# A change to a kernel

A Trainium2 kernel in raw Bass. Each change is traced through the code before it is run; then its result is given, and at the end why.

## The inputs

From the reference program:

~~~python
D_MODEL = 1024
BATCH = 1
SEQ = 256
DEPTH = 2
N_A = DEPTH // 2
N_B = DEPTH - N_A
POOL_WINDOWS = (2, 4, 8, 16)
POOL_GROUP = D_MODEL // len(POOL_WINDOWS)
N_HEADS = 16
HEAD_DIM = 64
N_KV_GROUPS = 4
HEADS_PER_GROUP = N_HEADS // N_KV_GROUPS
CMP_STRIDE = 16
CMP_LEN = 2 * CMP_STRIDE
CMP_HIDDEN = 128
SLC_BLOCK = 64
N_SELECT = 16
WINDOW = 512
Q_BLOCK = 64
N_BRANCH = 3
ROPE_THETA = 500000.0
ROT_DIM = HEAD_DIM // 4
D_FF = 2816
CONV_W = 3
PLE_DIM = 256
EPS = 1e-6
NEG = -1e30
FORCE_SCORE = 1e4
GRID_W = 64
CTX_LEN = 256
N_MOD = 6
SSD_HEADS = 16
SSD_HEAD_DIM = 64
SSD_INNER = SSD_HEADS * SSD_HEAD_DIM
SSD_GROUPS = 4
SSD_STATE = 128
SSD_CONV = 5
SSD_CHUNK = 128
SSD_BC = SSD_GROUPS * SSD_STATE
SSD_CONV_DIM = SSD_INNER + 2 * SSD_BC
SSD_STATE_COLS = SSD_CONV_DIM + 2 * SSD_HEADS
CF_CH = 1024
CF_KERNEL = 31
AB_IN = SSD_INNER + SSD_STATE_COLS + 2 * CF_CH
AB_OUT = SSD_INNER + CF_CH
HG_HEADS = 8
HG_DK = 128
HG_DV = D_MODEL // HG_HEADS
HG_KEY = HG_HEADS * HG_DK
def setup_inputs(seed=0):
    out = dict(first_inputs(seed))
    for name, value in second_inputs(seed + 1).items():
        if name != "x":
            out[name + "_2"] = value
    return out
def setup_inputs(seed=0):
    import zlib
    import numpy as np
    out = dict(_drawn_inputs(seed))
    spreads = {}
    factors = {'cmp_pos_k': 4.206,
     'cf_dw_b_2': 3.074,
     'cf_ln_b_2': 3.688,
     'hg_lb_2': 19.452,
     'norm_kv': 2.987,
     'ssd_conv_b_2': 3.086}
    for name, (base, spread) in spreads.items():
        noise = np.random.default_rng([zlib.crc32(name.encode()), seed]).standard_normal(out[name].shape)
        drawn = base * np.exp(spread * noise) if base else spread * noise
        out[name] = jnp.asarray(drawn.astype(out[name].dtype))
    for name, factor in factors.items():
        out[name] = (out[name] * factor).astype(out[name].dtype)
    return out
~~~

## The kernel

This version passes the check below. Parts that the changes do not touch are left out, as marked.

~~~python
from contextlib import ExitStack, contextmanager
import numpy as np
import concourse.bass as bass
from concourse import mybir
F32 = mybir.dt.float32
F32R = mybir.dt.float32r
BF16 = mybir.dt.bfloat16
I32 = mybir.dt.int32
U32 = mybir.dt.uint32
ALU = mybir.AluOpType
ACT = mybir.ActivationFunctionType
AX = mybir.AxisListType
P = 128
# ... lines 14 to 16 left out
T2 = 2 * T
EPS = 1e-6
NEG = -1e30
# ... lines 20 to 23 left out
HEADS, HD, GROUPS = 16, 64, 4
# ... lines 25 to 33 left out
def stage_semaphores(nc, stage, *names):
    sems = [nc.alloc_semaphore(f"{stage}_{n}") for n in names]
    yield sems
    nc.clear_and_free_semaphores(sems)
    nc.all_engine_barrier(sem_only=True)
# ... lines 39 to 44 left out
        self.ps = ctx.enter_context(nc.psum_tensor("ps", [P, 8, 512], F32))
# ... lines 46 to 55 left out
    def refill(self, sp, first, count, used, per=1, mult=1, base=0):
        count = max(0, min(count, self.n_slots - RING - first))
# ... lines 58 to 72 left out
        at = n % RING
# ... lines 74 to 78 left out
    squared, summed, rooted, _ = sems
# ... lines 80 to 84 left out
    squared, summed, _, _ = sems
    for t in range(KD):
        pe.wait_ge(squared, t + 1)
        mm = pe.matmul(k.ps[:, NORM_BANK, 0:n], k.ones[:, :], k.sq[:, t, 0:n], start=(t == 0), stop=(t == KD - 1))
    mm.then_inc(summed, 1)
def norm_vector(k, dve, sems, x, h, gain, n):
    _, _, rooted, normed = sems
# ... lines 92 to 99 left out
    k.ones = k.sb("ones", [P, P])
    k.ident = k.sb("ident", [P, P])
# ... lines 102 to 108 left out
        def _(sp):
            for to, of in loads:
                sp.dma_start(to, of).then_inc(loaded, 16)
            k.prefill(sp)
            sp.wait_ge(loaded, 16 * len(loads))
        @block.gpsimd
        def _(pool):
            pool.memset(k.ones[:, :], 1.0)
            pool.memset(k.eps[:, :], EPS)
            pool.memset(k.ident[:, :], 0.0).then_inc(cleared, 1)
            pool.wait_ge(cleared, 1)
            pool.affine_select(out=k.ident[:, :], in_=k.ident[:, :], compare_op=ALU.not_equal, fill=1.0,
                               base=0, pattern=[[-1, P]], channel_multiplier=1)
# ... lines 122 to 134 left out
            def _(sp):
                sp.dma_start(rcount[:, :, :], rcount_in).then_inc(loaded, 16)
                k.refill(sp, first, 2, mixed, mult=4)
            @block.scalar
            def _(act):
                norm_scalar(k, act, norm, x, T)
# ... lines 141 to 196 left out
        with stage_semaphores(nc, name, *NORM_SEMS, "rounded", "h_split", "used", "w_rounded", "w_split", "based", "conved", "gated",
                              "made", "hid_rounded", "hidden", "summed_down") as sems, \
# ... lines 199 to 202 left out
            def _(sp):
                k.refill(sp, first, 2 * (KF + DOWN_PAIRS), w_split, per=2)
            def matmul(pe, out, q, half, t, xt, start, stop):
                w = (w_hi[:, q % WB, half, t, :], w_lo[:, q % WB, half, t, :])
                return product_of_parts(pe, out, w, xt, start, stop)
# ... lines 208 to 314 left out
            def _(sp):
                sp.dma_start(pt[:, :, :], p_in).then_inc(loaded, 16)
                k.refill(sp, proj_slots, 2, projected, mult=4)
                k.refill(sp, gate_slots, KD, product)
# ... lines 319 to 348 left out
            def _(dve):
                norm_vector(k, dve, norm, x, k.h[:, :, 0:T], gain, T)
                for m in range(KD):
                    dve.wait_ge(gated, m + 1)
                    dve.wait_ge(kept, m + 1)
                    dve.tensor_tensor(proj[:, m, :], proj[:, m, :], gate[:, m % 2, :], ALU.mult).then_inc(applied, 1)
                    dve.drain()
                    dve.tensor_tensor(x[:, m, :], x[:, m, :], proj[:, m, :], ALU.add)
# ... lines 357 to 433 left out
                def _(sp):
                    for to, of in ((posf[:, :], pos), (small[:, :], cmp_small_in), (masks[:, :], masks_in),
                                   (gate_w[:, :, :], gate_w_in)):
                        sp.dma_start(to, of).then_inc(loaded, 16)
                    sp.wait_ge(norm[1], 1)
                    sp.dma_start(w1[:, :, :, :], cmp_w1_in).then_inc(w1_loaded, 16)
                    k.refill(sp, first, NK + NV + PAIRS, used)
                @block.gpsimd
                def _(pool):
                    pool.memset(vc[:, :, :], 0.0)
                    pool.memset(sc[:, :, :, :], 0.0)
                    pool.tensor_copy(ident_b[:, :], k.ident[:, :])
                    pool.wait_ge(loaded, 16 * LOADS)
                    pool.tensor_copy(mask_b[:, :], masks[:, 0:P])
                    pool.tensor_copy(cmask_b[:, :, :].rearrange("p q c -> p (q c)"), masks[:, P:P + 2 * NCMP])
                    pool.drain()
                    pool.sem_inc(cleared, 1)
# ... lines 451 to 807 left out
def linear_residual(k, name, first, inp, n, x, x_cols, modulated):
    nc = k.nc
    cond, bias, mods, weights, gains = modulated
    BANKS, MOD_BANK, TURN_BANK = 6, 6, 7
    with nc.sbuf_tensor(f"{name}_cond", [P, KD, MOD_CG], F32) as padded, nc.sbuf_tensor(f"{name}_rows", [P, MOD_RUN], F32) as rows, \
            stage_semaphores(nc, name, "product", "added", "mod_ready", "mod_used", "mod_taken", "mod_turned") as sems, \
            nc.Block(name=name, no_gpsimd_drain=True) as block:
        product, added, mod_ready, mod_used, mod_taken, mod_turned = sems
        PER = 1 + MOD_PER
        @block.sync
        def _(sp):
            for m in range(KD):
                for i in range(PER):
                    at = first + m * PER + i
                    if i < 2:
                        sp.wait_ge(mod_used if i else product, m + 1)
                    sp.dma_start(k.ring[:, at % RING], k.weights[at + RING]).then_inc(k.landed[at % RING], 16)
        @block.scalar
        def _(act):
            act.activation(padded[:, :, 0:2], cond, ACT.Silu).then_inc(mod_ready, 1)
            act.wait_ge(mod_used, KD)
            act.copy(rows[:, :], k.ps[:, MOD_BANK, :]).then_inc(mod_taken, 1)
# ... lines 830 to 846 left out
        def _(dve):
            dve.memset(padded[:, :, 2:], 0.0).then_inc(mod_ready, 1)
            for m in range(KD):
                dve.wait_ge(product, m + 1)
                dve.tensor_tensor(x[:, m, x_cols], k.ps[:, m % BANKS, 0:n], x[:, m, x_cols], ALU.add).then_inc(added, 1)
            dve.wait_ge(mod_turned, 1)
            mod_keep(k, dve, 0, TURN_BANK, bias, mods, weights, gains)
# ... lines 854 to 888 left out
    at = {}
    def put(name, arr):
        at[name] = (sum(c.shape[1] for c in cl), arr.shape[1])
# ... lines 892 to 911 left out
def first_block_shape_constants():
# ... lines 913 to 917 left out
    rope = np.zeros((P, 3 + P), np.float32)
# ... lines 919 to 938 left out
TT = T2 // P
SH, SP_, SG, SN = 16, 64, 4, 128
SREP = SH // SG
XBC = (SH * SP_ + 2 * SG * SN) // P
XS_TILES = SH * SP_ // P
SCONV, CFK = 5, 31
GRID = 64
ROWS = T // GRID
GH, GC = 8, 64
# ... lines 948 to 954 stand in the diff
def final_norm(k, x, gain, name):
    nc = k.nc
    with stage_semaphores(nc, name, *NORM_SEMS) as norm, nc.Block(name=name, no_gpsimd_drain=True) as block:
        @block.scalar
        def _(act):
            norm_scalar(k, act, norm, x, T)
        @block.tensor
        def _(pe):
            norm_tensor(k, pe, norm, T)
        @block.vector
        def _(dve):
            norm_vector(k, dve, norm, x, x, gain, T)
MOD_CG, MOD_RUN = 32, 512
# ... lines 968 to 974 left out
        at = j * MOD_RUN
        if at % D == 0:
            of = w(at // D)
        mm = pe.matmul(k.ps[j * MOD_CG:(j + 1) * MOD_CG, bank, :], padded[:, t, :], of[:, at % D:at % D + MOD_RUN],
                       start=(t == 0), stop=(t == KD - 1))
# ... lines 980 to 982 left out
        mm = pe.transpose(k.ps[:, bank, q * P:(q + 1) * P], rows[:, q * P:(q + 1) * P], k.ident[:, :])
# ... lines 984 to 988 left out
        of = k.ps[:, bank, q * P:(q + 1) * P].rearrange("p (j r) -> p j r", r=MOD_CG)[:, :, 0:2]
        b = bias[:, layer * N_MOD * KD:(layer + 1) * N_MOD * KD][:, tiles].unsqueeze(2).broadcast_to([P, P // MOD_CG, 2])
        last = dve.tensor_tensor(mods[:, layer, tiles, :], of, b, ALU.add)
    for which, scale in ((0, 1), (1, 4)):
# ... lines 993 to 1021 left out
    of = ap[:, t, j * T:(j + 1) * T]
    return of.rearrange("p (w r) -> p r w", r=ROWS) if by_column and j else of
def token_order(k, t, j, by_column):
    of = k.h[:, t, j * T:(j + 1) * T]
# ... lines 1026 to 1032 left out
def mod_norm_high(k, act, shift, made, h_hi, rounded, by_column=False):
    for t in range(KD):
        for j in range(SEGS):
            act.wait_ge(made, t * SEGS + j + 1)
            act.activation(segment(h_hi, t, j, by_column), token_order(k, t, j, by_column), ACT.Identity,
                           bias=shift[:, t, j:j + 1]).then_inc(rounded, 1)
def mod_norm_split(k, dve, norm, x, gain, shift, made, rounded, h_hi, h_lo, h_split, by_column=False):
# ... lines 1040 to 1042 left out
    for t in range(KD + 1):
        if t < KD:
            for j in range(SEGS):
                own = slice(j * T, (j + 1) * T)
# ... lines 1047 to 1054 left out
def cf_order():
    return [CFK // 2] + [j for j in range(CFK) if j != CFK // 2]
def tap_parts(of, to, j):
    s = j - CFK // 2
    lo, hi = max(0, -s), max(0, s)
    for rows in (1, ROWS):
        w = T // rows
        part = slice(0, T) if rows == 1 else slice(T, T2)
        yield (to[:, part].rearrange("p (r w) -> p r w", r=rows)[:, :, lo:w - hi],
               of[:, part].rearrange("p (r w) -> p r w", r=rows)[:, :, lo + s:w - hi + s])
def even_in(k, x, col, gain, shift, zs, xbc, dt, late_u, cond, padded, mod_bias, mods, weights, gains):
# ... lines 1066 to 1077 left out
    ftaps = col("cf_taps").rearrange("p (t j) -> p t j", j=CFK + 1)
    u, cf = k.sq, k.h
    keep = zs[:, KD - 2:, :]
    with ExitStack() as local:
# ... lines 1082 to 1088 left out
        scaled = (k.root, k.rstd)
        with stage_semaphores(nc, "even_in", *NORM_SEMS, "made", "rounded", "h_split", "used", "w_rounded", "w_split",
                              "gated", "freed", "based", "conved", "u_made", "dt_across", "dt_shifted", "dt_product",
                              "tap_scaled", "tap_added", "mod_used", "mod_taken", "mod_turned", "mod_kept", "mod_ready") as sems, \
                nc.Block(name="even_in", no_gpsimd_drain=True) as block:
            norm, (made, rounded, h_split, used, w_rounded, w_split, gated, freed, based, conved, u_made, dt_across, dt_shifted, dt_product,
                   tap_scaled, tap_added, mod_used, mod_taken, mod_turned, mod_kept, mod_ready) = sems[:4], sems[4:]
# ... lines 1096 to 1102 stand in the diff
            def whole(step, after):
                ends = first_mod + [MOD_LATE * KD]
                return [p for p in range(MOD_LATE) if 0 <= step - after < NM and ends[step - after] < (p + 1) * KD <= ends[step - after + 1]]
            @block.sync
# ... lines 1107 to 1249 left out
            def _(dve):
# ... lines 1251 to 1284 left out
                def step_logs():
                    dve.wait_ge(dt_product, 1)
                    bias = col("dt_bias").unsqueeze(1).broadcast_to([P, TT, 32])
# ... lines 1288 to 1313 left out
                for m in range(XBC):
# ... lines 1315 to 1330 left out
                    dve.sem_inc(freed, 1)
                    take_taps(share - share // 2)
def ssd(k, col, tri, dt, late_u, zs, xbc):
    nc = k.nc
    spare = k.sq[:, :, :].rearrange("p a b -> p (a b)")
    b_tok = spare[:, 0:TT * SG * SN].rearrange("p (t f) -> p t f", t=TT)
    states = spare[:, TT * SG * SN:].rearrange("p (d f) -> p d f", d=2)
    y = xbc[:, 0:XS_TILES, :]
    bf, cf_ = xbc[:, XS_TILES:XS_TILES + SG, :], xbc[:, XS_TILES + SG:, :]
    GW = SREP * SP_
    cf, ftaps = k.h, col("cf_taps").rearrange("p (t j) -> p t j", j=CFK + 1)
# ... lines 1342 to 1350 stand in the diff
            return act.activation(cf[:, m, :], of, ACT.Identity, scale=ftaps[:, m, j:j + 1], bias=ftaps[:, m, CFK:CFK + 1])
# ... lines 1352 to 1358 stand in the diff
        def sb(name, shape, dtype=F32):
            return local.enter_context(nc.sbuf_tensor(name, shape, dtype))
        xs_tok = sb("xs_tok", [P, TT, SH * SP_])
        la = sb("la", [P, TT, 2, SH])
        never = sb("never", [P, 2, P], BF16)
        ident_b = sb("ident_half", [P, P], BF16)
        acum = sb("acum", [P, TT, 2, SH])
        aneg = sb("aneg", [P, 2 * SH])
        nacum = sb("nacum", [P, TT, 2, SH])
        to_end = sb("to_end", [P, TT, 2, SH])
        cdec = sb("cdec", [P, TT, 2, SH])
        pick_head = sb("pick_head", [P, 2, SH], F32R)
# ... lines 1371 to 1508 stand in the diff
                        pe.matmul(k.ps[:, u % 2, h * P:(h + 1) * P], pick, ac_t[:, c, :], start=False, stop=True, skip_group_check=True)
                        if s:
                            pe.matmul(k.ps[:, 2 + u % 2, h * P:(h + 1) * P], pick, ac_t[:, c, :], start=True, stop=True)
                    if u >= 2:
                        pe.wait_ge(mixed, u - 1)
                    pe.matmul(k.ps[:, 4 + u % 2, 0:P], bf[:, g, c * P:(c + 1) * P], cf_[:, g, c * P:(c + 1) * P],
                              start=True, stop=True).then_inc(rows, 1)
                def back(u):
# ... lines 1517 to 1528 left out
                    if s:
                        pe.wait_ge(added, u - 2 * SG + 1)
                        for h in range(SREP):
                            hh = g * SREP + h
                            pe.matmul(places(h), states[:, d, hh * SP_:(hh + 1) * SP_], ce[:, u % 2, h, :],
                                      start=False, stop=True, skip_group_check=True)
# ... lines 1535 to 1562 stand in the diff
                        pool.wait_ge(summed, (i - 1) * SG)
                    pool.wait_ge(xdt_made, i + 1)
                    pool.tensor_tensor(heads(xw[:, i % 2, :]), heads(xdt[:, i % 2, :]),
                                       to_end[:, c, d, :].unsqueeze(2).broadcast_to([P, SH, SP_]), ALU.mult).then_inc(xw_made, 1)
                def fade(u):
                    s, d, c, g = units[u]
                    pool.wait_ge(summed, u + 1)
# ... lines 1570 to 1585 stand in the diff
                    s, d, c, _ = units[i * SG]
                    if i >= 2:
                        dve.wait_ge(summed, (i - 1) * SG)
                    dve.tensor_tensor(heads(xdt[:, i % 2, :]), heads(xs_tok[:, c, :]),
                                      dt4[:, c, d, :].unsqueeze(2).broadcast_to([P, SH, SP_]), ALU.mult).then_inc(xdt_made, 1)
                def front(u):
                    s, d, c, g = units[u]
                    dve.wait_ge(expd, u + 1)
                    if s:
                        dve.tensor_tensor(ce[:, u % 2], ce[:, u % 2], cf_[:, g, c * P:(c + 1) * P].unsqueeze(1).broadcast_to([P, SREP, P]),
                                          ALU.mult)
                    dve.tensor_tensor(seg[:, u % 2], seg[:, u % 2],
                                      k.ps[:, 4 + u % 2, 0:P].unsqueeze(1).broadcast_to([P, SREP, P]), ALU.mult).then_inc(mixed, 1)
# ... lines 1599 to 1606 stand in the diff
                    elif s < TT - 1:
                        dve.wait_ge(faded, u - 2 * SG + 1)
                        ad = dve.tensor_tensor(st, st, k.ps[:, 6 + u % 2, GW:2 * GW], ALU.add)
                    ad.then_inc(added, 1)
                def gate(u):
# ... lines 1612 to 1620 stand in the diff
                        back(u - 1)
                        if u - 1 >= NU - SG:
                            dve.drain()
# ... lines 1624 to 1647 left out
            def _(sp):
                sp.dma_start(late[0], late[1]).then_inc(late_landed, 16)
                k.refill(sp, first, NS, w_split, mult=2)
                sp.wait_ge(late_landed, 16)
# ... lines 1652 to 1785 left out
def moe(k, x, segs, gain, shift, gate, router_w, router_b, slot_number, tok_number, hbm, name):
# ... lines 1787 to 1791 left out
    with ExitStack() as local:
# ... lines 1793 to 1797 left out
        late = sb("late", [P, tt_n, EXPERTS])
# ... lines 1799 to 1801 left out
        with nc.sbuf_tensor(f"{name}_token_rows", [P, tt_n, D], F32) as rows:
# ... lines 1803 to 1821 left out
                              "turned", "kept", "rows_stored") as sems, nc.Block(name=f"{name}_route", no_gpsimd_drain=True) as block:
# ... lines 1823 to 1825 left out
            def _(sp):
                for tt in range(tt_n):
                    sp.wait_ge(kept, 2 * tt + 2)
                    sp.dma_start(rows_hbm[tt * P:(tt + 1) * P, :], rows[:, tt, :]).then_inc(rows_stored, 16)
                sp.wait_ge(rows_stored, 16 * tt_n)
# ... lines 1831 to 1856 left out
            def _(act):
                norm_scalar(k, act, norm, xin, n)
                mod_norm_shift(k, act, segs, shift, made, ready)
                act.wait_ge(routed, 1)
                act.activation(score[:, :, :, :].rearrange("p t g e -> p (t g e)"), k.ps[:, 6, 0:tt_n * EXPERTS], ACT.Sigmoid
                               ).then_inc(scored, 1)
                for u in range(UNITS):
                    act.wait_ge(turned, u + 1)
                    act.copy(rows[:, u // 2, u % 2 * 512:(u % 2 + 1) * 512], k.ps[:, u % BANKS, :]).then_inc(kept, 1)
# ... lines 1866 to 1939 left out
        tok = sb("tok", [P, tt_n, 2], F32R)
        idx = sb("idx", [P, 2], U32)
        got = sb("got", [P, 2, D])
        own = sb("own", [P, 2, KD, P], F32R)
# ... lines 1944 to 2208 left out
    with stage_semaphores(nc, f"{name}_combine", "scaled", "mixed", "turned", *[f"got{t}" for t in range(tt_n)]) as sems, \
            nc.Block(name=f"{name}_combine", no_gpsimd_drain=True) as block:
        (scaled, mixed, turned), got = sems[:3], sems[3:]
        @block.gpsimd
        def _(pool):
            for tt in range(tt_n):
                for c, to in enumerate((rows, other)):
                    pool.indirect_dma_start(out=to[:, tt, :], out_offset=None, in_=y_hbm,
                                            in_offset=bass.IndirectOffsetOnAxis(ap=pick[:, c, tt:tt + 1], axis=0)
                                            ).then_inc(got[tt], 16)
        @block.scalar
        def _(act):
            for tt in range(tt_n):
                act.wait_ge(got[tt], 32)
                act.mul(rows[:, tt, :], rows[:, tt, :], share[:, 0, tt:tt + 1]).then_inc(scaled, 1)
        @block.tensor
        def _(pe):
            for j in range(len(segs)):
                for tt in range(j * PER, (j + 1) * PER):
                    pe.wait_ge(mixed, tt + 1)
                    for m in range(KD):
                        at = m % 2 * T + tt % PER * P
                        mm = pe.transpose(k.ps[:, j * 4 + m // 2, at:at + P], rows[:, tt, m * P:(m + 1) * P], k.ident[:, :])
                mm.then_inc(turned, 1)
# ... lines 2233 to 2296 left out
            def _(act):
                with act.If(fullest > P):
                    with act.Fori(0, EXPERTS) as e:
                        for m in range(KE):
                            act.wait_ge(product, e * KE + m + 1)
                            act.wait_ge(hidden, e * KE + m + 1)
                            act.activation(act_g[:, m % 2, :], k.ps[:, m % 2, 0:n], ACT.Silu).then_inc(gated, 1)
# ... lines 2304 to 2326 left out
def odd_mixer(k, x, col, gain, shift, gate, hmask, reset):
# ... lines 2328 to 2330 left out
    with outer:
# ... lines 2332 to 2337 left out
        with ExitStack() as local:
# ... lines 2339 to 2362 left out
            PR, TURN, ATT, STATE, OUT = (0, 1, 2), 3, 4, (5, 6), 7
            with stage_semaphores(nc, "odd", *NORM_SEMS, "made", "rounded", "h_split", "used", "w_rounded", "w_split",
                                  "lb1", "lb2", "lb3", "v_made", "v_kept", "taken", "logged", "kx_made", "cum", "expd", "rels",
                                  "turned", "turn_kept", "atts", "att_kept", "states", "chained", "mixed", "kept") as sems, \
# ... lines 2367 to 2382 left out
                def _(sp):
                    k.refill(sp, in_slots, NS, w_split)
# ... lines 2385 to 2677 left out
            def _(sp):
                k.refill(sp, o_slots, 8, product)
            @block.scalar
            def _(act):
                for a in range(4):
                    act.activation(k.sq[:, a, :], oo[:, a, :], ACT.Square).then_inc(squared, 1)
                for a in range(4):
                    act.wait_ge(summed, a + 1)
                    act.activation(k.sq[:, 4 + a, :], k.ps[:, a, :], ACT.Sqrt, scale=1.0 / P, bias=k.eps[:, 0:1]).then_inc(rooted, 1)
# ... lines 2687 to 2721 left out
    late = KD
# ... lines 2723 to 2747 left out
        at[name] = (sum(c.shape[1] for c in cl), arr.shape[1])
# ... lines 2749 to 2772 left out
def second_block_shape_constants():
# ... lines 2774 to 2778 left out
    reset = (np.arange(T2) % GC != 0).astype(np.float32)
# ... lines 2780 to 2782 left out
def second_block(k, x, col, tri, hmask, reset, slot_number, tok_number, modulated, late, stop=None):
    hbm = (k.nc.dram_tensor("token_rows", [T2, D], F32).ap(), k.nc.dram_tensor("expert_rows", [EXPERTS * P, D], F32).ap())
    k.upto = tri[:, 0, :]
    cond, bias, mods, weights, gains = modulated
    def part(layer, i):
        return mods[:, layer, i * KD:(i + 1) * KD, :]
    router_w = col("router_w").rearrange("p (t e) -> p t e", t=KD)
    with ExitStack() as local:
        def sb(name, shape):
            return local.enter_context(k.nc.sbuf_tensor(name, shape, F32))
        zs = sb("zs", [P, KD, T2])
        cf = k.h
# ... lines 2795 to 2801 stand in the diff
    if stop == "mix0":
        return
    moe(k, x, (0, 1), gains[:, 0, 1], part(0, 3), part(0, 5), router_w, col("router_b"), slot_number, tok_number, hbm, "moe0")
# ... lines 2805 to 2810 left out
def build_program(nc, ins, out, n_slots, col_at):
    with ExitStack() as ctx:
        k = Kit(nc, ctx, ins["weights"], n_slots)
        stored = ctx.enter_context(nc.semaphore("stored"))
        both = k.sb("both", [P, KD, T2])
        small = k.sb("cols", [P, ins["cols"].shape[1]])
        masks = k.sb("masks", [P, 7 * P + T2 + 2 * TT])
        rope = k.sb("rope", [P, 3 + P])
        x = both[:, :, T:T2]
        tri = masks[:, 0:2 * P].rearrange("p (d l) -> p d l", d=2)
        hmask = masks[:, 2 * P:6 * P].rearrange("p (d l) -> p d l", d=4)
        reset = masks[:, 6 * P:6 * P + T2]
        slot_number = masks[:, 6 * P + T2:7 * P + T2]
        tok_number = masks[:, 7 * P + T2:]
        def col(name):
            at, n = col_at[name]
            return small[:, at:at + n]
# ... lines 2828 to 2834 stand in the diff
        mods = k.sb("mods", [P, 2, N_MOD * KD, 2])
        gains = k.sb("gains", [P, 2, 2, KD, 2])
        modulated = (col("cond").rearrange("p (t s) -> p t s", s=2), col("mod_b"), mods, (col("mix_g"), col("ffn_g")), gains)
        nsa(k, x, col("norm_kv"), col("norm_mix1"), ins["positions"], rope, ins["gate_w"],
            ins["cmp_w1"], ins["cmp_small"], ins["attn_masks"], modulated)
# ... lines 2840 to 2846 stand in the diff
            def _(sp):
                sp.dma_start(out, x).then_inc(stored, 16)
                sp.wait_ge(stored, 16)
def lay_out(a):
    first, parts, at = first_block_arrays(a)
# ... lines 2852 to 2863 left out
def kernel(**inputs):
    import concourse.bacc as bacc
    from concourse.bass_utils import run_bass_kernel_spmd
    arrays, at = lay_out({n: np.asarray(v) for n, v in inputs.items()})
    nc = bacc.Bacc("TRN2", target_bir_lowering=False, num_devices=1)
    ins = {n: nc.dram_tensor(f"in_{n}", v.shape, mybir.dt.from_np(v.dtype), kind="ExternalInput").ap()
# ... lines 2870 to 2875 left out
~~~

## The check

Each version is built for the chip and then run in the instruction-level simulator with its race detector on. The run must end, and the outputs must be finite and agree with the reference within bounds. A version can fail by a data race, a semaphore race, a deadlock, NaN or inf, wrong values, a read of memory that it has not written, or a refusal by the build. The simulator fills memory that was never written with NaN and refuses most reads of bytes that still belong to an earlier tile.

## Change 1, to the kernel above

~~~diff
--- before.py
+++ after.py
@@ -948,7 +948,7 @@
 NCH = T // GC
 EXPERTS, EGROUPS, EPG, TOPK = 16, 4, 4, 2
 DEXP = 512
-POOLED, PAIRED, ALONE, LATE_ALONE, LATE_POOLED = (2, 4, 5), (0, 1), (3,), 6, 7
+POOLED, PAIRED, ALONE, LATE = (2, 4, 5, 6), (0, 1), (3,), 7
 KE = DEXP // P
 def halves(ap):
     return ap.rearrange("p (s t) -> p s t", s=SEGS)
@@ -1096,7 +1096,7 @@
             BANKS = 4
             shared = [(m, j) for m in POOLED for j in cf_order()]
             def gated_input(m):
-                return late_u[:, m - LATE_ALONE, :] if m >= LATE_ALONE else u[:, m, :]
+                return late_u if m == LATE else u[:, m, :]
             FROM = 6
             def done(n):
                 return WB + 2 * n + 2
@@ -1342,9 +1342,9 @@
     dt_flat = dt[:, :, :].rearrange("p t c -> p (t c)")
     scaled = (k.root, k.rstd)
     pooled = cf_order()
-    EARLY = 16
+    EARLY = 6
     def scale_tap(act, i, added, count):
-        j, m, of = pooled[i], LATE_POOLED, late_u[:, LATE_POOLED - LATE_ALONE, :]
+        j, m, of = pooled[i], LATE, late_u
         if count >= 2:
             act.wait_ge(added, count - 1)
         if j == CFK // 2:
@@ -1352,7 +1352,7 @@
         return act.mul(scaled[i % 2][:, :], of, ftaps[:, m, j:j + 1])
     def add_tap(pool, i):
         if pooled[i] != CFK // 2:
-            for o, of in tap_parts(scaled[i % 2], cf[:, LATE_POOLED], pooled[i]):
+            for o, of in tap_parts(scaled[i % 2], cf[:, LATE], pooled[i]):
                 pool.tensor_tensor(o, of, o, ALU.add)
         pool.drain()
     with ExitStack() as local:
@@ -1371,138 +1371,43 @@
         ac_t = sb("ac_t", [P, TT, P], F32R)
         dt4 = dt[:, :, :].rearrange("p t (d h) -> p t d h", d=2)
         la_flat = la[:, :, :, :].rearrange("p t d h -> p (t d h)")
-        with stage_semaphores(nc, "ssd_prep", "a_ready", "la_ready", "cleared", "turned", "kept", "summed", "across", "rounded",
-                              "ended", "dt_abs", "dt_log", "late_scaled", "late_added") as sems, nc.Block(name="ssd_prep", no_gpsimd_drain=True) as block:
-            a_ready, la_ready, cleared, turned, kept, summed, across, rounded, ended, dt_abs, dt_log, late_scaled, late_added = sems
-            ROWS_D = 32
-            @block.tensor
-            def _(pe):
-                def turn_tokens(n):
-                    tt, b = divmod(n, 3)
-                    if n >= 5:
-                        pe.wait_ge(kept, n - 4)
-                    for j in range(4):
-                        mm = pe.transpose(k.ps[:, n % 5, j * P:(j + 1) * P], xbc[:, b * 4 + j, tt * P:(tt + 1) * P], k.ident[:, :])
-                    mm.then_inc(turned, 1)
-                for n in range(3):
-                    turn_tokens(n)
-                pe.wait_ge(la_ready, 1)
-                for c in range(TT):
-                    for d in range(2):
-                        at = (c * 2 + d) * SH
-                        pe.matmul(k.ps[:, 6, at:at + SH], tri[:, d, :], la[:, c, d, :], start=True, stop=True)
-                        mm = pe.matmul(k.ps[:, 7, at:at + SH], k.ones[:, :], la[:, c, d, :], start=True, stop=True)
-                mm.then_inc(summed, 1)
-                for c in range(TT):
-                    for d in range(2):
-                        mm = pe.matmul(k.ps[d * ROWS_D:d * ROWS_D + SH, 5, c * P:(c + 1) * P], la[:, c, d, :], tri[:, d, :],
-                                       start=True, stop=True)
-                mm.then_inc(across, 1)
-                for n in range(3, TT * 3):
-                    turn_tokens(n)
-            @block.gpsimd
-            def _(pool):
-                pool.memset(ac_t[:, :, :].bitcast(F32), 0.0)
-                pool.tensor_copy(ident_b[:, :], k.ident[:, :])
-                pool.drain()
-                pool.sem_inc(cleared, 1)
-                for i in range(EARLY):
-                    pool.wait_ge(late_scaled, i + 1)
-                    add_tap(pool, i)
-                    pool.sem_inc(late_added, 1)
-            @block.scalar
-            def _(act):
-                act.activation(aneg[:, :], col("a_log"), ACT.Exp).then_inc(a_ready, 1)
-                act.wait_ge(dt_abs, 1)
-                act.activation(la_flat, la_flat, ACT.Exp, scale=-1.0)
-                act.drain()
-                act.activation(la_flat, la_flat, ACT.Ln, bias=k.ones[:, 0:1]).then_inc(dt_log, 1)
-                def early_tap(i):
-                    scale_tap(act, i, late_added, i).then_inc(late_scaled, 1)
-                def keep_tokens(n):
-                    act.wait_ge(turned, n + 1)
-                    tt, b = divmod(n, 3)
-                    to = xs_tok[:, tt, b * 512:(b + 1) * 512] if b < 2 else b_tok[:, tt, :]
-                    act.activation(to, k.ps[:, n % 5, :], ACT.Copy).then_inc(kept, 1)
-                for n in range(3):
-                    keep_tokens(n)
-                    early_tap(n)
-                act.wait_ge(across, 1)
-                act.wait_ge(cleared, 1)
-                for d in range(2):
-                    own = slice(d * ROWS_D, d * ROWS_D + SH)
-                    act.copy(ac_t[own, :, :].rearrange("p c l -> p (c l)"), k.ps[own, 5, :]).then_inc(rounded, 1)
-                for n in range(3, TT * 3):
-                    keep_tokens(n)
-                    early_tap(n)
-                act.wait_ge(ended, 1)
-                for a in (to_end, cdec):
-                    act.activation(a[:, :, :, :], a[:, :, :, :], ACT.Exp)
-                for i in range(TT * 3, EARLY):
-                    early_tap(i)
-                for m in range(XS_TILES):
-                    act.mul(y[:, m, :], y[:, m, :], col("ssd_d")[:, m:m + 1])
-            @block.vector
-            def _(dve):
-                def late_taps(count):
-                    m, of = LATE_ALONE, late_u[:, 0, :]
-                    for j in alone[:count]:
-                        if j == CFK // 2:
-                            dve.tensor_scalar(cf[:, m, :], of, ftaps[:, m, j:j + 1], ftaps[:, m, CFK:CFK + 1], ALU.mult, ALU.add)
-                        else:
-                            for o, i in tap_parts(of, cf[:, m], j):
-                                dve.scalar_tensor_tensor(o, i, ftaps[:, m, j:j + 1], o, ALU.mult, ALU.add)
-                        dve.drain()
-                    del alone[:count]
-                dve.scalar_tensor_tensor(la_flat, dt_flat, -1.0, dt_flat, ALU.mult, ALU.max).then_inc(dt_abs, 1)
-                alone = cf_order()
-                late_taps(2)
-                dve.wait_ge(a_ready, 1)
-                dve.tensor_scalar(aneg[:, :], aneg[:, :], -1.0, None, ALU.mult)
-                dve.wait_ge(dt_log, 1)
-                dve.scalar_tensor_tensor(dt_flat, dt_flat, 0.0, la_flat, ALU.max, ALU.add)
-                dve.drain()
-                dve.tensor_tensor(la[:, :, :, :].rearrange("p t d h -> p t (d h)"), dt[:, :, :],
-                                  aneg[:, :].unsqueeze(1).broadcast_to([P, TT, 2 * SH]), ALU.mult).then_inc(la_ready, 1)
-                halves_of = [k.ident[:, i * 2 * ROWS_D:(i + 1) * 2 * ROWS_D].rearrange("p (d r) -> p d r", d=2)[:, :, 0:SH]
-                             for i in range(2)]
-                dve.tensor_tensor(pick_head[:, :, :], halves_of[0], halves_of[1], ALU.add)
-                dve.tensor_scalar(never[:, :, :], tri[:, :, :], 1.0, -NEG, ALU.subtract, ALU.mult)
-                late_taps(4)
-                dve.wait_ge(summed, 1)
-                flat = [a[:, :, :, :].rearrange("p t d h -> p (t d h)") for a in (acum, to_end, nacum, cdec)]
-                dve.tensor_copy(flat[0], k.ps[:, 6, 0:TT * 2 * SH])
-                dve.tensor_copy(flat[3], k.ps[:, 7, 0:TT * 2 * SH])
-                dve.drain()
-                dve.tensor_scalar(flat[2], flat[0], -1.0, None, ALU.mult)
-                dve.tensor_tensor(flat[1], flat[3], flat[0], ALU.subtract).then_inc(ended, 1)
-                late_taps(2)
-                dve.wait_ge(rounded, 2)
-                for d in range(2):
-                    own = slice(d * ROWS_D, d * ROWS_D + SH)
-                    low = slice(2 * ROWS_D + d * ROWS_D, 2 * ROWS_D + d * ROWS_D + SH)
-                    dve.tensor_tensor(ac_t[low, :, :].rearrange("p c l -> p (c l)"), k.ps[own, 5, :],
-                                      ac_t[own, :, :].rearrange("p c l -> p (c l)"), ALU.subtract)
-                late_taps(len(alone))
         xdt = sb("xdt", [P, 2, SH * SP_])
         xw = sb("xw", [P, 2, SH * SP_])
         seg = sb("seg", [P, 2, SREP, P])
         ce = sb("ce", [P, 2, SREP, P])
         units = [(s, d, (s if d == 0 else s ^ 1), g) for s in range(TT) for d in range(2) for g in range(SG)]
         NU = len(units)
-        with stage_semaphores(nc, "ssd", "rows", "expd", "mixed", "summed", "added", "xdt_made", "xw_made", "faded", "late_scaled", "late_added") as sems, \
-                nc.Block(name="ssd_scan", no_gpsimd_drain=True) as block:
-            rows, expd, mixed, summed, added, xdt_made, xw_made, faded, late_scaled, late_added = sems
+        ROWS_D = 32
+        GROUPS, FIRST = TT * 3, TT // 2 * 3
+        def group_bank(n):
+            return n % 5 if n < FIRST else 2 + n % 2
+        with stage_semaphores(nc, "ssd", "a_ready", "la_ready", "cleared", "turned", "kept", "sums", "across", "rounded", "ended",
+                              "rows_made", "decayed", "dt_abs", "dt_log", "late_scaled", "late_added", "rows", "expd", "mixed",
+                              "summed", "added", "xdt_made", "xw_made", "faded") as sems, \
+                nc.Block(name="ssd", no_gpsimd_drain=True) as block:
+            (a_ready, la_ready, cleared, turned, kept, sums, across, rounded, ended, rows_made, decayed, dt_abs, dt_log, late_scaled,
+             late_added, rows, expd, mixed, summed, added, xdt_made, xw_made, faded) = sems
             def heads(ap):
                 return ap.rearrange("p (h e) -> p h e", e=SP_)
             @block.tensor
             def _(pe):
+                def turn_tokens(n):
+                    tt, b = divmod(n, 3)
+                    if n >= FIRST:
+                        pe.wait_ge(kept, max(n - 1, 5))
+                    elif n >= 5:
+                        pe.wait_ge(kept, n - 4)
+                    for j in range(4):
+                        mm = pe.transpose(k.ps[:, group_bank(n), j * P:(j + 1) * P], xbc[:, b * 4 + j, tt * P:(tt + 1) * P], k.ident[:, :])
+                    mm.then_inc(turned, 1)
                 def front(u):
                     s, d, c, g = units[u]
                     if u >= 2:
                         pe.wait_ge(expd, u - 1)
                     pe.matmul(k.ps[:, u % 2, :].rearrange("p (h l) -> p h l", h=SREP), ident_b[:, :],
                               never[:, d, :].unsqueeze(1).broadcast_to([P, SREP, P]), start=True, stop=False, skip_group_check=True)
+                    if u == 2 * SG:
+                        pe.wait_ge(kept, GROUPS)
                     for h in range(SREP):
                         hh = g * SREP + h
                         pick = pick_head[:, d, hh:hh + 1].broadcast_to([P, P])
@@ -1535,28 +1440,41 @@
                     pe.wait_ge(xw_made, u // SG + 1)
                     pe.matmul(k.ps[:, 6 + u % 2, GW:2 * GW], b_tok[:, c, g * SN:(g + 1) * SN], xw[:, v, g * GW:(g + 1) * GW],
                               start=True, stop=True).then_inc(summed, 1)
+                for n in range(4):
+                    turn_tokens(n)
+                pe.wait_ge(la_ready, 1)
+                for c in range(TT):
+                    for d in range(2):
+                        mm = pe.matmul(k.ps[d * ROWS_D:d * ROWS_D + SH, 5, c * P:(c + 1) * P], la[:, c, d, :], tri[:, d, :],
+                                       start=True, stop=True)
+                mm.then_inc(across, 1)
+                for c in range(TT):
+                    for d in range(2):
+                        at = (c * 2 + d) * SH
+                        pe.matmul(k.ps[:, 6, at:at + SH], tri[:, d, :], la[:, c, d, :], start=True, stop=True)
+                        mm = pe.matmul(k.ps[:, 7, at:at + SH], k.ones[:, :], la[:, c, d, :], start=True, stop=True)
+                mm.then_inc(sums, 1)
+                for n in range(4, FIRST):
+                    turn_tokens(n)
+                pe.wait_ge(cleared, 1)
+                pe.wait_ge(rows_made, 1)
+                pe.wait_ge(kept, FIRST)
                 front(0)
                 front(1)
+                pe.wait_ge(ended, 1)
                 for u in range(NU):
                     back(u)
                     if u + 2 < NU:
                         front(u + 2)
-            @block.scalar
-            def _(act):
-                for u, (s, d, c, g) in enumerate(units):
-                    act.wait_ge(rows, u + 1)
-                    if u >= 2:
-                        act.wait_ge(summed, u - 1)
-                    for h in range(SREP):
-                        ex = act.activation(seg[:, u % 2, h, :], k.ps[:, u % 2, h * P:(h + 1) * P], ACT.Exp,
-                                            bias=nacum[:, c, d, g * SREP + h:g * SREP + h + 1])
-                    if s:
-                        ex = act.activation(ce[:, u % 2].rearrange("p h l -> p (h l)"), k.ps[:, 2 + u % 2, :], ACT.Exp)
-                    ex.then_inc(expd, 1)
-                    if EARLY + u < CFK:
-                        scale_tap(act, EARLY + u, late_added, u).then_inc(late_scaled, 1)
+                    if FIRST + u < GROUPS:
+                        turn_tokens(FIRST + u)
             @block.gpsimd
             def _(pool):
+                def take_tap(i):
+                    if i < CFK:
+                        pool.wait_ge(late_scaled, i + 1)
+                        add_tap(pool, i)
+                        pool.sem_inc(late_added, 1)
                 def weigh(i):
                     s, d, c, _ = units[i * SG]
                     if i >= 2:
@@ -1570,16 +1488,63 @@
                     st = heads(states[:, d, g * GW:(g + 1) * GW])
                     pool.tensor_tensor(st, st, cdec[:, c, d, g * SREP:(g + 1) * SREP].unsqueeze(2).broadcast_to([P, SREP, SP_]),
                                        ALU.mult).then_inc(faded, 1)
+                pool.memset(ac_t[:, :, :].bitcast(F32), 0.0)
+                pool.tensor_copy(ident_b[:, :], k.ident[:, :])
+                pool.drain()
+                pool.sem_inc(cleared, 1)
+                for i in range(EARLY):
+                    take_tap(i)
+                pool.wait_ge(decayed, 1)
                 weigh(0)
                 for u in range(NU):
                     if u % SG == 0 and u // SG + 1 < NU // SG:
                         weigh(u // SG + 1)
-                    if EARLY + u < CFK:
-                        pool.wait_ge(late_scaled, u + 1)
-                        add_tap(pool, EARLY + u)
-                        pool.sem_inc(late_added, 1)
+                    take_tap(EARLY + u)
                     if 2 * SG <= u < NU - 2 * SG:
                         fade(u)
+            @block.scalar
+            def _(act):
+                def keep_tokens(n):
+                    act.wait_ge(turned, n + 1)
+                    tt, b = divmod(n, 3)
+                    to = xs_tok[:, tt, b * 512:(b + 1) * 512] if b < 2 else b_tok[:, tt, :]
+                    act.activation(to, k.ps[:, group_bank(n), :], ACT.Copy).then_inc(kept, 1)
+                def late_tap(i):
+                    if i < CFK:
+                        scale_tap(act, i, late_added, i).then_inc(late_scaled, 1)
+                act.activation(aneg[:, :], col("a_log"), ACT.Exp).then_inc(a_ready, 1)
+                act.wait_ge(dt_abs, 1)
+                act.activation(la_flat, la_flat, ACT.Exp, scale=-1.0)
+                act.drain()
+                act.activation(la_flat, la_flat, ACT.Ln, bias=k.ones[:, 0:1]).then_inc(dt_log, 1)
+                for n in range(4):
+                    keep_tokens(n)
+                    late_tap(n)
+                act.wait_ge(across, 1)
+                act.wait_ge(cleared, 1)
+                for d in range(2):
+                    own = slice(d * ROWS_D, d * ROWS_D + SH)
+                    act.copy(ac_t[own, :, :].rearrange("p c l -> p (c l)"), k.ps[own, 5, :]).then_inc(rounded, 1)
+                for n in range(4, FIRST):
+                    keep_tokens(n)
+                act.wait_ge(ended, 1)
+                act.activation(to_end[:, :, :, :], to_end[:, :, :, :], ACT.Exp)
+                act.activation(cdec[:, :, :, :], cdec[:, :, :, :], ACT.Exp).then_inc(decayed, 1)
+                for i in range(4, EARLY):
+                    late_tap(i)
+                for u, (s, d, c, g) in enumerate(units):
+                    act.wait_ge(rows, u + 1)
+                    if u >= 2:
+                        act.wait_ge(summed, u - 1)
+                    for h in range(SREP):
+                        ex = act.activation(seg[:, u % 2, h, :], k.ps[:, u % 2, h * P:(h + 1) * P], ACT.Exp,
+                                            bias=nacum[:, c, d, g * SREP + h:g * SREP + h + 1])
+                    if s:
+                        ex = act.activation(ce[:, u % 2].rearrange("p h l -> p (h l)"), k.ps[:, 2 + u % 2, :], ACT.Exp)
+                    ex.then_inc(expd, 1)
+                    if FIRST + u < GROUPS:
+                        keep_tokens(FIRST + u)
+                    late_tap(EARLY + u)
             @block.vector
             def _(dve):
                 def spread(i):
@@ -1599,8 +1564,15 @@
                 def back(u):
                     s, d, c, g = units[u]
                     dve.wait_ge(summed, u + 1)
-                    yy = y[:, 2 * g:2 * g + 2, c * P:(c + 1) * P]
-                    ad = dve.tensor_tensor(yy, yy, k.ps[:, 6 + u % 2, 0:GW].rearrange("p (a l) -> p a l", a=2), ALU.add)
+                    tok = slice(c * P, (c + 1) * P)
+                    if s % 2 == 0:
+                        for i in range(2):
+                            m = 2 * g + i
+                            ad = dve.scalar_tensor_tensor(y[:, m, tok], y[:, m, tok], skip[:, m:m + 1],
+                                                          k.ps[:, 6 + u % 2, i * P:(i + 1) * P], ALU.mult, ALU.add)
+                    else:
+                        yy = y[:, 2 * g:2 * g + 2, tok]
+                        ad = dve.tensor_tensor(yy, yy, k.ps[:, 6 + u % 2, 0:GW].rearrange("p (a l) -> p a l", a=2), ALU.add)
                     st = states[:, d, g * GW:(g + 1) * GW]
                     if s == 0:
                         ad = dve.tensor_copy(st, k.ps[:, 6 + u % 2, GW:2 * GW])
@@ -1612,9 +1584,38 @@
                     g = units[u][3]
                     for m in (2 * g, 2 * g + 1):
                         dve.tensor_tensor(zs[:, m, :], y[:, m, :], zs[:, m, :], ALU.mult)
+                skip = col("ssd_d")
+                dve.scalar_tensor_tensor(la_flat, dt_flat, -1.0, dt_flat, ALU.mult, ALU.max).then_inc(dt_abs, 1)
+                dve.wait_ge(a_ready, 1)
+                dve.tensor_scalar(aneg[:, :], aneg[:, :], -1.0, None, ALU.mult)
+                dve.wait_ge(dt_log, 1)
+                dve.scalar_tensor_tensor(dt_flat, dt_flat, 0.0, la_flat, ALU.max, ALU.add)
+                dve.drain()
+                dve.tensor_tensor(la[:, :, :, :].rearrange("p t d h -> p t (d h)"), dt[:, :, :],
+                                  aneg[:, :].unsqueeze(1).broadcast_to([P, TT, 2 * SH]), ALU.mult).then_inc(la_ready, 1)
+                halves_of = [k.ident[:, i * 2 * ROWS_D:(i + 1) * 2 * ROWS_D].rearrange("p (d r) -> p d r", d=2)[:, :, 0:SH]
+                             for i in range(2)]
+                dve.tensor_tensor(pick_head[:, :, :], halves_of[0], halves_of[1], ALU.add)
+                dve.tensor_scalar(never[:, :, :], tri[:, :, :], 1.0, -NEG, ALU.subtract, ALU.mult)
+                dve.wait_ge(rounded, 2)
+                for d in range(2):
+                    own = slice(d * ROWS_D, d * ROWS_D + SH)
+                    low = slice(2 * ROWS_D + d * ROWS_D, 2 * ROWS_D + d * ROWS_D + SH)
+                    lw = dve.tensor_tensor(ac_t[low, :, :].rearrange("p c l -> p (c l)"), k.ps[own, 5, :],
+                                           ac_t[own, :, :].rearrange("p c l -> p (c l)"), ALU.subtract)
+                lw.then_inc(rows_made, 1)
+                dve.wait_ge(sums, 1)
+                flat = [a[:, :, :, :].rearrange("p t d h -> p (t d h)") for a in (acum, to_end, nacum, cdec)]
+                dve.tensor_copy(flat[0], k.ps[:, 6, 0:TT * 2 * SH])
+                dve.tensor_copy(flat[3], k.ps[:, 7, 0:TT * 2 * SH])
+                dve.drain()
+                dve.tensor_scalar(flat[2], flat[0], -1.0, None, ALU.mult)
+                dve.tensor_tensor(flat[1], flat[3], flat[0], ALU.subtract).then_inc(ended, 1)
+                dve.wait_ge(kept, 3)
                 spread(0)
                 for u in range(NU):
                     if u % SG == 0 and u // SG + 1 < NU // SG:
+                        dve.wait_ge(kept, GROUPS if u // SG + 1 >= TT else FIRST)
                         spread(u // SG + 1)
                     front(u)
                     if u:
@@ -2795,7 +2796,7 @@
         dt = sb("dt", [P, TT, 2 * SH])
         with k.nc.sbuf_tensor("xbc", [P, XBC, T2], F32) as xbc:
             padded = xbc[:, XBC - 2, 0:KD * MOD_CG].rearrange("p (t r) -> p t r", t=KD)
-            late_u = late[0].rearrange("p (m t) -> p m t", m=2)
+            late_u = late[0]
             even_in(k, x, col, gains[:, 0, 0], part(0, 0), zs, xbc, dt, late_u, cond, padded, bias, mods, weights, gains)
             ssd(k, col, tri, dt, late_u, zs, xbc)
         even_out(k, x, col, zs, cf, part(0, 2), late)
@@ -2828,7 +2829,7 @@
         def taps(i):
             return col(f"taps{i}").rearrange("p (t f) -> p t f", f=4)
         constants(k, [(x, ins["x"]), (both[:, :, 0:T], ins["context"]), (small[:, :], ins["cols"]),
-                      (masks[:, 0:2 * P], ins["masks"][:, 0:2 * P]), (masks[:, 6 * P + T2:], ins["masks"][:, 6 * P + T2:]), (rope[:, :], ins["rope"])])
+                      (masks[:, 0:2 * P], ins["masks"][:, 0:2 * P]), (masks[:, 6 * P:], ins["masks"][:, 6 * P:]), (rope[:, :], ins["rope"])])
         pool_mixer(k, x, col("norm_mix0"), col("pool_scale"), ins["rcount"])
         conv_ffn(k, x, col("norm_ffn0"), taps(0), "ffn0")
         ple(k, x, col("norm_ple0"), ins["ple_in"][0], "ple0")
@@ -2840,7 +2841,7 @@
         conv_ffn(k, x, col("norm_ffn1"), taps(1), "ffn1")
         ple(k, x, col("norm_ple1"), ins["ple_in"][1], "ple1")
         final_norm(k, x, col("norm_final"), "norm_first")
-        second_block(k, both, col, tri, hmask, reset, slot_number, tok_number, modulated, (masks[:, 2 * P:6 * P + T2], ins["masks"][:, 2 * P:6 * P + T2]))
+        second_block(k, both, col, tri, hmask, reset, slot_number, tok_number, modulated, (masks[:, 2 * P:6 * P], ins["masks"][:, 2 * P:6 * P]))
         final_norm(k, x, col("final_g"), "norm_second")
         with nc.Block(name="store") as block:
             @block.sync
~~~

### Trace

1. The hunks, in order.
   - Constants: `POOLED` gains 6. `LATE_ALONE` and `LATE_POOLED` become `LATE = 7`.
   - `gated_input`: tile 6 moves to `u[:, 6]` (`k.sq`); tile 7 is the whole of `late_u`.
   - `EARLY` 16 → 6; `scale_tap` and `add_tap` use `LATE`.
   - The `ssd_prep` block is removed. Its work joins the scan in one block with 24 semaphores. Touched: banks 0–7, `ac_t`, `xs_tok`, `b_tok`, `la`, `to_end`, `cdec`.
   - PE, Pool, ACT and DVE preludes are added, with `kept` waits inside the scan.
   - DVE `back`: the `ssd_d` factor is fused for even `s`.
   - Late mask range is now `2P:6P`; `constants` loads from `6P`.

2. Sizes. TT = 4, SG = 4, NU = 32, GROUPS = 12, FIRST = 6. Units 0–3 use chunk 0, 4–7 chunk 1, 8–11 chunk 1, 12–15 chunk 0. Units 16–31 use chunks 2, 3, 3, 2. The late area is 4·128 = 512 columns, exactly T2, so `late_u = late[0]` fits one tile. Columns from 6P hold `reset` and the two number tables, and the one DMA in `constants` writes all of them.

3. Tile 6 in `even_in`. `shared` grows from 93 to 124 taps. Its input lies in `k.sq`, which `ssd` overwrites with `b_tok` and `states`. Does any tap of tile 6 remain in `ssd`? The `late_taps` routine is gone and `scale_tap` touches only tile 7, so none does. The loop that spreads `shared` over Pool is left out; the verdict cannot rest on it.

4. Token-group banks. Groups 0–5 use banks 0, 1, 2, 3, 4, 0; groups 6–11 use 2, 3, 2, 3, 2, 3. Group 5 waits `kept` 1, which frees bank 0. Group 6 waits 5, and group 2 (bank 2) needed 3. Group 8 waits 7, so group 6 has left bank 2. Group 11 waits 10, so group 9 has left bank 3. ACT may read bank 2 while PE writes bank 3, which are different banks.

5. Scan banks against the prelude. `front(0)` writes banks 0 and 4 and `front(1)` writes 1 and 5. Before them PE has `pe.wait_ge(rows_made, 1)` and `pe.wait_ge(kept, FIRST)`. Bank 5 is read by ACT (`rounded`), then by DVE after `rounded` 2; `rows_made` rides on the last DVE read. Banks 6 and 7 are copied by DVE after `sums`. `ended` comes after those copies and a drain, and `pe.wait_ge(ended, 1)` stands before `back(0)`. Banks 2 and 3 become scan banks at u = 8, where `s` turns 1; `front(8)` has `pe.wait_ge(kept, GROUPS)` before the first write to `2 + u % 2`. The earlier matmul there writes only bank 0. All of these close.

6. Operands without the removed block boundary. `ident_b` and the `ac_t` zeros: Pool drains, then raises `cleared`, which both ACT and PE wait for. `never` and `pick_head` are DVE writes before `lw`, with no semaphore of their own. Does `rows_made` cover them? The Trainium skill, on PSUM, calls the VectorE queue strict FIFO, with engine-attached updates firing on completion. It also describes, on VectorE, a pipeline flush per op, but warns that this is not a visibility fence for a following read. Here the readers are on PE. DVE passes a wait on `rounded` and runs two more tensor ops, the last of which carries the increment, so `rows_made` covers the two earlier writes.

7. Decay tables. DVE writes `nacum`, then `to_end` with `ended`. ACT waits `ended` before its exponentials and before any `bias=nacum` read. `decayed` rides on the second exponential, and Pool waits for it before `weigh(0)`. `fade` reads `cdec` later on the same Pool stream. `aneg` is negated, then another op and a drain precede its read. DVE rewrites `la` only after `dt_log`.

8. Token data. `spread(0)` reads chunk 0, groups 0 and 1; it waits `kept` 3. `spread(1)` at u = 0 reads chunk 1, groups 3 and 4; it waits 6. `spread(4)` at u = 12 reads chunk 2, groups 6 and 7; the condition 12//4+1 ≥ 4 gives a wait for 12. PE reads `b_tok` of chunks 0 and 1 behind `kept` 6, and of chunks 2 and 3 behind `kept` 12.

9. Fused skip. Each chunk must be multiplied by `ssd_d` once, at its first addition. Chunk 0 is met first at s = 0, d = 0 and chunk 1 at s = 0, d = 1; chunks 2 and 3 at s = 2. Odd `s` only adds. The slices `i * P` match the former `(a l)` view. Each instruction has one PSUM tensor input, in `in1`, within the PSUM page's one-input limit. Could `y` change before its transpose? `y` aliases `xbc`. DVE writes chunks 0 and 1 after `summed`, which follows groups 0–5 on PE. Groups 6–11 read columns 256–511, disjoint from those writes. Columns of chunks 2 and 3 are written only from u = 16, behind `summed` 17. `ad` is rebound to the state op where there is one, so `added` still rises once per unit.

10. Taps. ACT at tap i waits `late_added` ≥ i−1, so `scaled[i % 2]` has been used. Tap 0 writes `cf[:, 7]` under `late_scaled`. Both sides take 0–5, then 6 + u, ending at 30 for u = 24. The count of 31 matches CFK.

11. Deadlock, prelude. ACT keeps 0–3 with taps 0–3; tap 3 needs two Pool taps, which need only `late_scaled`. PE gives `across` after `la_ready`, and DVE reaches that through `a_ready` and `dt_log`, both raised before any keep. ACT then gives `rounded`, DVE `rows_made`, then `ended` after `sums`. PE groups 4 and 5 need at most `kept` 1. Pool's taps 4 and 5 come from ACT after `decayed`, so Pool passes both.

12. Deadlock, scan. At u = 0 ACT raises `expd` before waiting for `turned` 7. PE reaches group 6 after `back(0)` and `front(2)`, which need `expd` 1, `mixed` 1 and `xw_made` 1; none needs group 6. At u = 5 ACT waits `turned` 12; PE's iteration 5 has `front(7)`, needing `expd` 6, raised earlier in that same ACT iteration. `turn_tokens(11)` needs `kept` 10, from ACT iteration 3. `front(8)` in PE iteration 6 needs `kept` 12, from ACT iteration 5. ACT's tap 11 there needs Pool's tap 9, in Pool iteration 3, whose `weigh` calls are already fed. In a middle trip, u = 16, Pool's `weigh(5)` waits `summed` 16 and DVE has spread it at its own u = 16. The last units add no keep or tap. No cycle appears.

13. Resources. 24 semaphores here are fewer than the 25 of the `even_in` stage. SBUF tiles keep the same order in the same `ExitStack`, and no tile is added.

14. Weighing. No printed access lacks an order and no value path changes meaning. The riskiest new access is the scan's write to banks 2 and 3 after the interleaved transposes, closed by `pe.wait_ge(kept, GROUPS)` at u = 8. The residual doubt is the unprinted Pool schedule for 124 shared taps. The forecast is a pass.

Verdict before the run: it passes the check (chance of passing: 86 in 100).

### Result

The version passed the check. It also gave the right result on a Trainium2 chip.

## Why change 1 passed

A near version deadlocked:

~~~text
DeadlockException: Deadlock detected!
simulate(): machine quiescent with 45 timeline(s) still parked — deadlock:
  core 0 I-11578: parked on SemWait { wait: SyncWait { sync_type: semaphore, id: 130, ant_name: Some("ssd_mixed"), wait_mode: sem_ge_imm, wait_value: Some(5), wait_reg: None }, receive_overhead_ns: 29 }
  core 0 I-12296: parked on SemWait { wait: SyncWait { sync_type: semaphore, id: 133, ant_name: Some("ssd_xdt_made"), wait_mode: sem_ge_imm, wait_value: Some(3), wait_reg: None }, receive_overhead_ns: 35 }
[cut]
~~~

From that version to this one:

~~~diff
--- before.py
+++ after.py
@@ -1616,5 +1616,5 @@
                 for u in range(NU):
                     if u % SG == 0 and u // SG + 1 < NU // SG:
-                        dve.wait_ge(kept, GROUPS if u else FIRST)
+                        dve.wait_ge(kept, GROUPS if u // SG + 1 >= TT else FIRST)
                         spread(u // SG + 1)
                     front(u)
~~~

The easiest place to break is the DVE wait before `spread(u // SG + 1)`. Groups 6 to 11 are turned inside PE's scan loop, after `back(u)` and `front(u + 2)`, so a DVE wait on `kept` can stop the fronts that PE needs.

The near version used `GROUPS if u else FIRST`. At `u` = 4 DVE had raised `mixed` to 4 and waited for `kept` 12. PE's iteration 4 contains `front(6)`, whose `pe.wait_ge(mixed, u - 1)` asks for 5. PE had then issued groups only through 9, so `kept` could reach at most 10. Likely the message's `ssd_mixed` wait for 5 is in `back(4)`, which PE runs before `front(6)`; the waiting engine is not named and part of `back` is left out. Its `ssd_xdt_made` wait for 3 fits Pool's `weigh(2)`, fed by the blocked `spread(2)`.

This version asks for 12 only when `u // SG + 1 >= TT`. Blocks 1 to 3 read chunks 1, 1 and 0, covered by `kept` 6. Block 4, at `u` = 12, is the first to read chunk 2. By then `mixed` is 12, and PE needs no DVE front beyond those already done to reach group 11 in iteration 5. The rule comes from the code's own order and waits.

The trace in hindsight. The forecast was right. Step 8 found the correct wait values: 6 for `spread(1)` and 12 for `spread(4)` at `u` = 12. Step 12 followed PE, ACT and Pool but did not test DVE's `kept` waits against PE's `mixed` waits, which is the cycle of the near version.

Step 13 is false: "24 semaphores here" should be 23; the 25 of `even_in` is correct. Step 1 has the same false count, "one block with 24 semaphores".

Steps 3 and 14 left the Pool schedule of the 124 shared taps open because its lines are left out; the result settles that doubt for this version.

To carry over. When setup work is interleaved into a scan loop, take each wait on its count, find the producer's iteration that supplies that value, and check that no earlier wait of the producer needs work behind the waiting line. Where asking for more could close a cycle, ask only for the count the next read or write needs.
